# A change to a kernel

A Trainium2 kernel in Tile for eight cores. Each change is traced through the code before it is run; then its result is given, and at the end why.

## The inputs

From the reference program:

~~~python
D_MODEL = 1024
BATCH = 1
SEQ = 2048
DEPTH = 1
CHUNK = 64
LRU_WIDTH = 512
LRU_HEADS = 8
LRU_HEAD_DIM = LRU_WIDTH // LRU_HEADS
LRU_CONV_WIDTH = 4
LRU_C = 8.0
GMLP_WIDTH = 512
GMLP_GROUPS = 4
GMLP_GROUP_DIM = GMLP_WIDTH // GMLP_GROUPS
GMLP_BLOCK = 128
MIX_WIDTH = LRU_WIDTH + GMLP_WIDTH
IN_COLS = 2 * LRU_WIDTH + 2 * GMLP_WIDTH
D_FF = 3 * D_MODEL
FFN_CONV_WIDTH = 3
N_MOD = 6
EPS = 1e-6
kernel_name = "hybrid_rglru_gmlp_convffn_block"
_first_inputs = setup_float32
_narrow_inputs = setup_float32
~~~

The reference program's inputs, by name, type and shape, before any split over the cores:

~~~text
x: bfloat16 [1, 2048, 1024]
c: bfloat16 [1, 1024]
w_ada: bfloat16 [1, 1024, 6144]
b_ada: bfloat16 [1, 6144]
g_mix_pre: bfloat16 [1, 1024]
g_mix_post: bfloat16 [1, 1024]
w_in: bfloat16 [1, 1024, 2048]
conv_w: bfloat16 [1, 4, 512]
conv_b: bfloat16 [1, 512]
w_rgate: bfloat16 [1, 8, 64, 64]
b_rgate: bfloat16 [1, 8, 64]
w_igate: bfloat16 [1, 8, 64, 64]
b_igate: bfloat16 [1, 8, 64]
lru_a: bfloat16 [1, 512]
v_norm_g: bfloat16 [1, 512]
v_norm_b: bfloat16 [1, 512]
w_spatial: bfloat16 [1, 4, 128, 128]
b_spatial: bfloat16 [1, 4, 128]
g_lru_out: bfloat16 [1, 512]
g_gmlp_out: bfloat16 [1, 512]
w_out: bfloat16 [1, 1024, 1024]
g_ffn_pre: bfloat16 [1, 1024]
g_ffn_post: bfloat16 [1, 1024]
w_up: bfloat16 [1, 1024, 6144]
ffn_conv_w: bfloat16 [1, 3, 6144]
ffn_conv_b: bfloat16 [1, 6144]
w_down: bfloat16 [1, 3072, 1024]
~~~

## The kernel

This version passes the check below.

~~~python
import contextlib
from concourse import bass, mybir
from concourse.libnrt import (
    TRN2_NUM_CORES_PER_NODE,
    PhysicalAddress,
    get_dma_mask_from_physical,
    logical_to_physical_core_id,
)
from concourse.masks import make_identity
AF = mybir.ActivationFunctionType
OP = mybir.AluOpType
F32 = mybir.dt.float32
BF = mybir.dt.bfloat16
AX = mybir.AxisListType
ET = mybir.EngineType
EPS = 1e-6
ALL8 = ("core_a", "core_b", "hbm")
EARLY = 9
def input_shard_spec():
    return {"c": (None, ALL8), "w_ada": (None, ALL8, None)}
def kernel(tc, ins, outs):
    nc = tc.nc
    ins = {k: v[:] for k, v in ins.items()}
    out = outs[0][:][0]
    x = ins["x"][0]
    groups = [list(range(8))]
    w_in, w_out, w_up, w_down = (ins[k][0] for k in ("w_in", "w_out", "w_up", "w_down"))
    w_ada = ins["w_ada"][0]
    sync_dep = mybir.DependencyInfo(mybir.DependencyClass.Sync, mybir.DependencyReason.DATA)
    with (
        tc.sbuf_pool(name="const", bufs=1) as cp,
        tc.sbuf_pool(name="ring", bufs=8) as wp,
        tc.sbuf_pool(name="work", bufs=2) as tp,
        tc.psum_pool(name="ps", bufs=8) as pp,
        contextlib.ExitStack() as stack,
        tc.manual_schedule(engines={ET.PE, ET.Activation, ET.DVE, ET.Pool, ET.SP}),
    ):
        mp = stack.enter_context(tc.sbuf_pool(name="mid", bufs=1))
        def ps(shape=(128, 512), dt=F32):
            return pp.tile(list(shape), dt, tag="ps", name="ps")
        def rows(ap):
            return ap.flatten().rearrange("(r p) -> r p", p=128)
        V, A, P, T = nc.vector, nc.scalar, nc.gpsimd, nc.tensor
        flight = []
        def stream(dst, src, after=None):
            d = nc.sync.dma_start(out=dst, in_=src)
            if len(flight) >= 3:
                tc.add_manual_dep(d.ins, flight[-3], sync_dep, reason="bounded queue")
            if after is not None:
                tc.add_manual_dep(d.ins, after, sync_dep, reason="after a send")
            flight.append(d.ins.name)
        def kmaj(w, c0, after=None, nm="wk"):
            t = wp.tile([128, 8, 512], BF, tag="w", name=nm)
            src = w[:, c0 : c0 + 512].rearrange("(k p) c -> p k c", p=128)
            stream(t[:, 0:4, :], src[:, 0:4, :])
            stream(t[:, 4:8, :], src[:, 4:8, :], after)
            return t
        def rmaj(w, r0, after=None, nm="wr"):
            t = wp.tile([128, 4, 1024], BF, tag="w", name=nm)
            src = w[r0 : r0 + 512, :].rearrange("(k p) c -> p k c", p=128)
            stream(t[:, 0:2, :], src[:, 0:2, :])
            stream(t[:, 2:4, :], src[:, 2:4, :], after)
            return t
        ones = cp.tile([128, 512], BF, name="ones")
        V.memset(ones[:], 1.0)
        xb = cp.tile([128, 2, 1024], BF, name="xb")
        xh = mp.tile([4, 1024], BF, name="xh")
        spid = nc.sync.partition_id()
        xq = mp.tile([128, 32], BF, name="xq")
        x_halo_rows = x[bass.ds((spid * 256 + 2044) % 2048, 4), :]
        nc.sync.dma_start(out=xb[:, 1, :], in_=x[bass.ds(spid * 256 + 128, 128), :])
        nc.sync.dma_start(out=xq[:], in_=x_halo_rows.rearrange("r (a b) -> (r a) b", b=32))
        nc.sync.dma_start(out=xb[:, 0, :], in_=x[bass.ds(spid * 256, 128), :])
        nc.sync.dma_start(out=xh[:], in_=x_halo_rows)
        c_t = cp.tile([128, 1], BF, name="c_t")
        A.dma_start(out=c_t[:], in_=ins["c"].rearrange("a p -> p a"))
        ada01 = mp.tile([128, 2048], BF, tag="m4a", name="ada01")
        A.dma_start(out=ada01[:, 0:1024], in_=w_ada[:, 0:1024])
        A.dma_start(out=ada01[:, 1024:2048], in_=w_ada[:, 1024:2048])
        la = cp.tile([128, 4], BF, name="la")
        A.dma_start(out=la[:], in_=ins["lru_a"][0].rearrange("(b p) -> p b", p=128))
        dum = cp.tile([128, 1], F32, name="dum")
        A.activation(dum[:], ones[:, 0:1], AF.Tanh)
        def rowset(names, eng, nm):
            n = sum(k for _, k in names)
            t = mp.tile([n, 128], BF, name=nm)
            off, pos = {}, 0
            for name, k in names:
                eng.dma_start(out=t[pos : pos + k, :], in_=rows(ins[name]))
                off[name] = pos
                pos += k
            return t, off
        pE, offE = rowset(
            [("b_ada", 48), ("g_mix_pre", 8), ("conv_w", 16), ("conv_b", 4), ("b_rgate", 4), ("b_igate", 4)], P, "pE"
        )
        parts, everys = [], []
        for i, n in enumerate((16, 8, 24)):
            parts.append(cp.tile([128, n], F32, name=f"part{i}"))
            everys.append(cp.tile([128, 8, n], F32, name=f"every{i}"))
        class Gather:
            def __init__(self, dst, name):
                self.dst = dst
                self.ctx = tc.collective(replica_groups=groups, shared_outs=[dst], sems=1, stream=name)
                self.cc = self.ctx.__enter__()
            def send(self, src):
                cc = self.cc
                (recv,) = cc.sems
                inc = cc.remote_dma_broadcast_einops(self.dst, src, remote_sem=recv, repeat="R p f -> S p R f")
                cc.wait_inc(recv, inc, acquire=[self.dst])
                self.ctx.__exit__(None, None, None)
        x_mod0 = Gather(everys[0][:], "mod0")
        ident = cp.tile([128, 128], BF, name="ident")
        make_identity(nc, ident[:])
        mhalf = cp.tile([128, 2], F32, name="mhalf")
        V.memset(mhalf[:], -0.5)
        mrow = cp.tile([128, 8], F32, name="mrow")
        V.memset(mrow[:], 1.0)
        V.memset(mrow[:, 0:1], 0.0)
        cA = cp.tile([128, 4, 9], F32, name="cA")
        cH = cp.tile([128, 4, 9], F32, name="cH")
        V.memset(cA[:], 0.0)
        V.memset(cH[:], 0.0)
        hall = cp.tile([128, 9, 16], BF, name="hall")
        V.memset(hall[:, 0, :], 0.0)
        wg = []
        for nm in ("w_rgate", "w_igate"):
            t = cp.tile([128, 4, 128], BF, name="bd_" + nm)
            V.memset(t[:], 0.0)
            wg.append(t)
        blk = mp.tile([128, 4], F32, name="blk")
        V.memset(blk[:], 0.0)
        for r_ in range(4):
            V.memset(blk[r_ * 32 : r_ * 32 + 32, r_ : r_ + 1], 1.0)
        zeros = mp.tile([128, 256], F32, name="zeros")
        V.memset(zeros[:], 0.0)
        vpid = V.partition_id()
        maskrow = mp.tile([128, 259], BF, name="maskrow")
        V.memset(maskrow[:], 1.0)
        V.tensor_copy(out=maskrow[:, 0:3], in_=mrow[:, bass.ds(vpid, 1)].broadcast_to([128, 3]))
        def tiny(nm, n=1, p=128, bufs=2):
            return tp.tile([p, n], F32, tag=nm, name=nm, bufs=bufs)
        def pw(dst, src):
            n = src.shape[-1]
            P.tensor_tensor(out=dst, in0=src, in1=mhalf[: src.shape[0], 0:n], op=OP.pow)
        def keep_busy(n, w=512):
            pw_ = ps()
            for _ in range(n):
                T.matmul(pw_[:, 0:w], lhsT=ones[:, 0:128], rhs=ones[:, 0:w], start=True, stop=True)
        keep_busy(5)
        cth = cp.tile([128, 1], F32, name="cth")
        A.activation(cth[:], c_t[:], AF.Tanh, scale=0.5)
        chalf = cp.tile([128, 1], F32, name="chalf")
        V.tensor_scalar(out=chalf[:], in0=c_t[:], scalar1=0.5, scalar2=None, op0=OP.mult)
        cact = cp.tile([128, 1], BF, name="cact")
        V.scalar_tensor_tensor(out=cact[:], in0=cth[:], scalar=1.0, in1=chalf[:], op0=OP.add, op1=OP.mult)
        def mod_mm(pm, src, b0, b1):
            for b in range(b0, b1):
                T.matmul(pm[:, b : b + 1], lhsT=src[:, b * 128 : (b + 1) * 128], rhs=cact[:], start=True, stop=True)
        pm0 = ps((128, 16))
        mod_mm(pm0, ada01, 0, 8)
        keep_busy(3)
        mod_mm(pm0, ada01, 8, 16)
        keep_busy(1, 256)
        ab = cp.tile([128, 4], F32, name="ab")
        e = cp.tile([128, 4], F32, name="e")
        d = cp.tile([128, 4], F32, name="d")
        s = cp.tile([128, 4], F32, name="s")
        s2 = cp.tile([128, 4], F32, name="s2")
        acc = cp.tile([128, 4], F32, name="acc")
        relu = cp.tile([128, 4], F32, name="relu")
        sp = cp.tile([128, 4], F32, name="sp")
        sp2 = cp.tile([128, 4], F32, name="sp2")
        spm4 = cp.tile([128, 4], F32, name="spm4")
        def softplus():
            yield V.tensor_scalar(out=d[:], in0=e[:], scalar1=2.0, scalar2=None, op0=OP.add)
            yield V.reciprocal(out=d[:], in_=d[:])
            yield V.tensor_tensor(out=s[:], in0=e[:], in1=d[:], op=OP.mult)
            yield V.tensor_tensor(out=s2[:], in0=s[:], in1=s[:], op=OP.mult)
            yield V.tensor_scalar(out=acc[:], in0=s2[:], scalar1=1.0 / 13, scalar2=None, op0=OP.mult)
            for kk in (11, 9, 7, 5, 3):
                yield V.scalar_tensor_tensor(
                    out=acc[:], in0=acc[:], scalar=1.0 / kk, in1=s2[:], op0=OP.add, op1=OP.mult
                )
            yield V.tensor_scalar(
                out=relu[:], in0=la[:], scalar1=-1.0, scalar2=0.0, op0=OP.mult, op1=OP.max
            )
            yield V.scalar_tensor_tensor(out=acc[:], in0=acc[:], scalar=1.0, in1=s[:], op0=OP.add, op1=OP.mult)
            yield V.scalar_tensor_tensor(
                out=sp[:], in0=acc[:], scalar=2.0, in1=relu[:], op0=OP.mult, op1=OP.add
            )
            yield V.tensor_scalar(out=sp2[:], in0=sp[:], scalar1=2.0, scalar2=None, op0=OP.mult)
            yield V.tensor_scalar(out=spm4[:], in0=sp[:], scalar1=-4.0, scalar2=None, op0=OP.mult)
        soft = softplus()
        def step(n):
            for _ in range(n):
                next(soft, None)
        xn = mp.tile([128, 2, 1024], BF, tag="m4b", name="xn")
        scr = tp.tile([128, 1024], BF, tag="scq", name="scq")
        xhs = mp.tile([4, 1024], BF, name="xhs")
        xhq = mp.tile([128, 32], BF, name="xhq")
        sah, sch, rh = tiny("sah"), tiny("sch"), tiny("rh")
        sums = {t: (tiny("sa"), tiny("sb"), tiny("sc"), tiny("r")) for t in (1, 0)}
        rx = {}
        def stat_a(t):
            sa, sb, sc, r = sums[t]
            A.activation(scr[:, 0:512], xb[:, t, 0:512], AF.Square, accum_out=sa[:])
            V.scalar_tensor_tensor(
                out=scr[:, 512:1024], in0=xb[:, t, 512:1024], scalar=1.0, in1=xb[:, t, 512:1024],
                op0=OP.mult, op1=OP.mult, accum_out=sb[:],
            )
        def stat_b(t):
            sa, sb, sc, r = sums[t]
            V.tensor_scalar(out=sc[:], in0=sb[:], scalar1=sa[:], scalar2=1024 * EPS, op0=OP.add, op1=OP.add)
            pw(r[:], sc[:])
            rx[t] = r
        def xnorm(t):
            V.tensor_scalar(
                out=xn[:, t, :], in0=xb[:, t, :], scalar1=rx[t][:], scalar2=32.0, op0=OP.mult, op1=OP.mult
            )
        stat_a(1)
        A.activation(xhq[:], xq[:], AF.Square, accum_out=sah[:])
        pxh = ps((4, 1))
        T.matmul(pxh[:], lhsT=blk[:], rhs=sah[:], start=True, stop=True)
        keep_busy(3)
        stat_b(1)
        p0_copy = V.tensor_copy(out=parts[0][:], in_=pm0[:, 0:16]).ins.name
        V.tensor_scalar(out=sch[0:4], in0=pxh[:], scalar1=1024 * EPS, scalar2=None, op0=OP.add)
        pw(rh[0:4], sch[0:4])
        x_mod0.send(parts[0][:])
        x_mod1 = Gather(everys[1][:], "mod1")
        stat_a(0)
        A.activation(ab[:], la[:], AF.Abs)
        A.activation(e[:], ab[:], AF.Exp, scale=-1.0)
        xnorm(1)
        stat_b(0)
        V.tensor_scalar(out=xhs[:], in0=xh[:], scalar1=rh[0:4], scalar2=32.0, op0=OP.mult, op1=OP.mult)
        step(4)
        xnorm(0)
        cE = cp.tile([128, 84], F32, name="cE")
        ptE = ps((128, 84), BF)
        banks = [ps((128, 3, 260), BF) for _ in range(3)]
        def bank(k, lo, hi):
            return banks[k // 3][:, k % 3, lo:hi]
        def transp(t):
            for k in range(8):
                T.transpose(bank(k, 4 + t * 128, 132 + t * 128), xn[:, t, k * 128 : (k + 1) * 128], ident[:])
        transp(1)
        T.transpose(ptE[:], pE[:], ident[0:84, 0:84])
        A.copy(cE[:], ptE[:])
        for k in range(8):
            T.transpose(bank(k, 0, 4), xhs[:, k * 128 : (k + 1) * 128], ident[0:4, 0:4])
        sh1 = cp.tile([128, 16], F32, name="sh1")
        V.tensor_reduce(out=sh1[:], in_=everys[0][:].rearrange("p r f -> p f r"), axis=AX.X, op=OP.add)
        def colE(name, i=0, n=1):
            return cE[:, offE[name] + i : offE[name] + i + n]
        transp(0)
        dconv = mp.tile([128, 4, 4, 128], BF, name="dconv")
        def diag(b, eng):
            for k in range(4):
                w = colE("conv_w", 4 * k + b)
                if eng is V:
                    V.tensor_scalar(out=dconv[:, b, k, :], in0=ident[:], scalar1=w, scalar2=None, op0=OP.mult)
                else:
                    A.activation(dconv[:, b, k, :], ident[:], AF.Copy, scale=w)
        S1 = cp.tile([128, 8], F32, name="S1")
        step(1)
        V.tensor_tensor(out=sh1[:], in0=sh1[:], in1=colE("b_ada", 0, 16), op=OP.add)
        step(1)
        V.scalar_tensor_tensor(
            out=S1[:], in0=sh1[:, 8:16], scalar=1.0, in1=colE("g_mix_pre", 0, 8), op0=OP.add, op1=OP.mult
        )
        hT = mp.tile([128, 8, 288], BF, name="hT")
        def modulate(eng, dst, src, k, S, sh):
            if eng is V:
                V.tensor_scalar(
                    out=dst, in0=src, scalar1=S[:, k : k + 1], scalar2=sh[:, k : k + 1], op0=OP.mult, op1=OP.add
                )
            else:
                A.activation(dst, src, AF.Identity, scale=S[:, k : k + 1], bias=sh[:, k : k + 1])
        KORD = (0, 3, 1, 2, 4, 5, 6, 7)
        for k in KORD:
            modulate(A if k // 3 == 1 else V, hT[:, k, 28:288], bank(k, 0, 260), k, S1, sh1)
            step(k // 3 != 1)
        step(20)
        diag(0, A)
        diag(1, A)
        diag(2, V)
        win = {}
        t = wp.tile([128, 8, 512], BF, tag="w", name="win0")
        src0 = w_in[:, 0:512].rearrange("(k p) c -> p k c", p=128)
        stream(t[:, 0:4, :], src0[:, 0:4, :])
        stream(t[:, 4:6, :], src0[:, 4:6, :], p0_copy)
        stream(t[:, 6:8, :], src0[:, 6:8, :])
        win[0] = t
        for i, nm in enumerate(("w_rgate", "w_igate")):
            wv = ins[nm][0].rearrange("(b two) i j -> two i b j", two=2)
            for h in range(2):
                nc.sync.dma_start(out=wg[i][h * 64 : h * 64 + 64, :, h * 64 : h * 64 + 64], in_=wv[h])
        ada2 = mp.tile([128, 1024], BF, name="ada2")
        stream(ada2[:], w_ada[:, 2048:3072])
        win[3] = kmaj(w_in, 1536, None, "win3")
        win[2] = kmaj(w_in, 1024, None, "win2")
        win[1] = kmaj(w_in, 512, None, "win1")
        wout = {}
        wout[0] = rmaj(w_out, 0, None, "wout0")
        wsp = mp.tile([128, 4, 128], BF, name="wsp")
        P.dma_start(out=wsp[:], in_=ins["w_spatial"][0].rearrange("g i j -> i g j"))
        vnb = mp.tile([128, 512], BF, name="vnb")
        P.dma_start(out=vnb[:], in_=ins["v_norm_b"].broadcast_to([128, 512]))
        bsp = mp.tile([1, 512], BF, name="bsp")
        P.dma_start(out=bsp[:], in_=ins["b_spatial"].rearrange("a g i -> a (g i)"))
        pL, offL = rowset(
            [("g_mix_post", 8), ("g_ffn_pre", 8), ("g_ffn_post", 8), ("g_lru_out", 4), ("g_gmlp_out", 4),
             ("v_norm_g", 4)], P, "pL",
        )
        pb = mp.tile([96, 128], BF, name="pb")
        pc = mp.tile([96, 128], BF, name="pc")
        fcw = rows(ins["ffn_conv_w"])
        P.dma_start(out=pb[:], in_=fcw[0:96, :])
        P.dma_start(out=pc[0:48, :], in_=fcw[96:144, :])
        P.dma_start(out=pc[48:96, :], in_=rows(ins["ffn_conv_b"]))
        av = mp.tile([128, 4, 256], F32, name="av")
        qv = mp.tile([128, 4, 256], F32, name="qv")
        hl = mp.tile([128, 4, 256], F32, name="hl")
        Ac = mp.tile([128, 4, 256], F32, name="Ac")
        carry = cp.tile([128, 2, 4], F32, name="carry")
        pz, zbs, pxs, xcbs, pgs, tis = {}, {}, {}, {}, {}, {}
        def z_mm(b, lo=0, hi=8):
            if lo == 0:
                pz[b] = ps((128, 259))
            for k in KORD[lo:hi]:
                T.matmul(
                    pz[b][:], lhsT=win[0][:, k, b * 128 : (b + 1) * 128], rhs=hT[:, k, 29:288],
                    start=(k == 0), stop=(k == 7),
                )
        def z_out(b):
            zbs[b] = tp.tile([128, 259], BF, tag="zb", name="zb", bufs=3)
            V.tensor_tensor(out=zbs[b][:], in0=pz[b][:], in1=maskrow[:], op=OP.mult)
        def conv_mm(b):
            pxs[b] = ps((128, 256))
            for k in range(4):
                T.matmul(
                    pxs[b][:], lhsT=dconv[:, b, k, :], rhs=zbs[b][:, k : k + 256], start=(k == 0), stop=(k == 3)
                )
        def conv_out(b):
            xcbs[b] = tp.tile([128, 256], BF, tag="xcb", name="xcb", bufs=4)
            V.tensor_scalar(out=xcbs[b][:], in0=pxs[b][:], scalar1=colE("conv_b", b), scalar2=None, op0=OP.add)
        def gates_mm(b):
            pgs[b] = ps((128, 2, 256))
            for i in range(2):
                row = offE[("b_rgate", "b_igate")[i]] + b
                T.matmul(
                    pgs[b][:, i, :], lhsT=pE[:], rhs=ident[0:84, row : row + 1].broadcast_to([84, 256]),
                    start=True, stop=False,
                )
                T.matmul(pgs[b][:, i, :], lhsT=wg[i][:, b, :], rhs=xcbs[b][:], start=False, stop=True)
        def gate_act(b):
            tri = tp.tile([128, 2, 256], F32, tag="tri", name="tri")
            A.activation(tri[:], pgs[b][:], AF.Tanh, scale=0.5)
            A.activation(av[:, b, :], tri[:, 0, :], AF.Exp, scale=spm4[:, b : b + 1], bias=spm4[:, b : b + 1])
            A.activation(qv[:, b, :], tri[:, 0, :], AF.Tanh, scale=sp2[:, b : b + 1], bias=sp2[:, b : b + 1])
            tis[b] = tri
        def gate_in(b):
            ti = tis[b][:, 1, :]
            P.tensor_tensor(out=ti, in0=ti, in1=xcbs[b][:], op=OP.mult)
            P.tensor_tensor(out=hl[:, b, :], in0=ti, in1=xcbs[b][:], op=OP.add)
        def gate_vec(b):
            V.scalar_tensor_tensor(
                out=hl[:, b, :], in0=av[:, b, :], scalar=1.0, in1=hl[:, b, :], op0=OP.add, op1=OP.mult
            )
        def decay_scan(b):
            V.tensor_tensor_scan(
                out=Ac[:, b, :], data0=av[:, b, :], data1=zeros[:], initial=1.0, op0=OP.mult, op1=OP.add
            )
        uT = mp.tile([128, 2, 4, 128], BF, name="uT")
        gT = mp.tile([128, 2, 4, 128], BF, name="gT")
        vn = mp.tile([128, 2, 512], BF, name="vn")
        pv, pu, pg = {}, {}, {}
        def v_mm(t, k0=0, k1=8):
            if k0 == 0:
                pv[t] = ps()
            for k in range(k0, k1):
                T.matmul(
                    pv[t][:], lhsT=hT[:, k, 32 + t * 128 : 160 + t * 128], rhs=win[3][:, k, :],
                    start=(k == 0), stop=(k == 7),
                )
        def c_mm(dst, t, w, b0=0, b1=4):
            if b0 == 0:
                dst[t] = ps((128, 4, 128))
            for b in range(b0, b1):
                for k in range(8):
                    T.matmul(
                        dst[t][:, b, :], lhsT=w[:, k, b * 128 : (b + 1) * 128],
                        rhs=hT[:, k, 32 + t * 128 : 160 + t * 128], start=(k == 0), stop=(k == 7),
                    )
        def colL(name, i=0, n=1):
            return cL[:, offL[name] + i : offL[name] + i + n]
        wsT = mp.tile([128, 4, 128], BF, name="wsT")
        Tb = mp.tile([128, 4, 128], F32, name="Tb")
        cL = cp.tile([128, 36], F32, name="cL")
        fcol = cp.tile([128, 192], F32, name="fcol")
        call = cp.tile([128, 8, 8], F32, name="call")
        gcs = {}
        def mod_cols(i, b0, n, name):
            m = cp.tile([128, n], F32, name=name)
            V.tensor_reduce(out=m[:], in_=everys[i][:].rearrange("p r f -> p f r"), axis=AX.X, op=OP.add)
            V.tensor_tensor(out=m[:], in0=m[:], in1=colE("b_ada", b0, n), op=OP.add)
            return m
        def gate_cols(nm, m):
            gcs[nm] = cp.tile([128, 8], BF, name="gc" + nm)
            V.scalar_tensor_tensor(
                out=gcs[nm][:], in0=m, scalar=32.0, in1=colL(nm, 0, 8), op0=OP.mult, op1=OP.mult
            )
        def gate_rows(nm, G):
            for half in range(2):
                pG = ps()
                for k in range(4):
                    kk = half * 4 + k
                    T.matmul(
                        pG[:, k * 128 : (k + 1) * 128], lhsT=gcs[nm][:, kk : kk + 1].broadcast_to([128, 128]),
                        rhs=ident[:], start=True, stop=True,
                    )
                A.copy(G[:, half * 512 : (half + 1) * 512], pG[:])
        z_mm(0, 0, 4)
        z_mm(1, 0, 4)
        z_mm(0, 4, 8)
        z_mm(1, 4, 8)
        z_out(0)
        z_mm(2, 0, 4)
        z_out(1)
        conv_mm(0)
        conv_mm(1)
        conv_out(0)
        z_mm(2, 4, 8)
        conv_out(1)
        gates_mm(0)
        gate_act(0)
        z_out(2)
        gate_in(0)
        gates_mm(1)
        gate_act(1)
        diag(3, V)
        z_mm(3, 0, 4)
        conv_mm(2)
        conv_out(2)
        z_mm(3, 4, 8)
        z_out(3)
        decay_scan(0)
        pm1 = ps((128, 8))
        mod_mm(pm1, ada2, 0, 8)
        V.tensor_copy(out=parts[1][:], in_=pm1[:, 0:8])
        x_mod1.send(parts[1][:])
        x_carry = Gather(call[:], "carry")
        gate_in(1)
        gates_mm(2)
        gate_act(2)
        conv_mm(3)
        conv_out(3)
        v_mm(1, 0, 4)
        gate_in(2)
        gates_mm(3)
        gate_act(3)
        gate_in(3)
        ptA = ps((128, 740), BF)
        T.transpose(ptA[:, 0:36], pL[:], ident[0:36, 0:36])
        T.transpose(ptA[:, 36:132], pb[:], ident[0:96, 0:96])
        T.transpose(ptA[:, 132:228], pc[:], ident[0:96, 0:96])
        for g in range(4):
            T.transpose(ptA[:, 228 + g * 128 : 356 + g * 128], wsp[:, g, :], ident[:])
        v_mm(1, 4, 8)
        gate_vec(0)
        decay_scan(1)
        gate_vec(1)
        decay_scan(2)
        gate_vec(2)
        decay_scan(3)
        gate_vec(3)
        V.tensor_copy(out=carry[:, 0, :], in_=Ac[:, :, 255])
        V.tensor_copy(out=cL[:], in_=ptA[:, 0:36])
        for b0, b1 in ((0, 1), (1, 2), (2, 4)):
            A.activation(qv[:, b0:b1, :], qv[:, b0:b1, :], AF.Sqrt, scale=0.25)
        A.copy(wsT[:].rearrange("p a b -> p (a b)"), ptA[:, 228:740])
        A.copy(fcol[:], ptA[:, 36:228])
        c_mm(pu, 1, win[2])
        def bx(b):
            (P if b > 1 else V).tensor_tensor(out=hl[:, b, :], in0=hl[:, b, :], in1=qv[:, b, :], op=OP.mult)
        def state_scan(b):
            V.tensor_tensor_scan(
                out=hl[:, b, :], data0=av[:, b, :], data1=hl[:, b, :], initial=0.0, op0=OP.mult, op1=OP.add
            )
        md1 = mod_cols(1, 16, 8, "md1")
        gate_cols("g_mix_post", md1[:])
        bx(2)
        bx(3)
        bx(0)
        bx(1)
        P.memset(wsT[64:128, :, 0:64], 0.0)
        for b in range(4):
            state_scan(b)
        h_copy = V.tensor_copy(out=carry[:, 1, :], in_=hl[:, :, 255]).ins.name
        c_mm(pg, 1, win[1])
        pT = ps((128, 4, 128))
        for g in range(4):
            T.matmul(pT[:, g, :], lhsT=vnb[:, g * 128 : (g + 1) * 128], rhs=wsT[:, g, :], start=True, stop=False)
            T.matmul(pT[:, g, :], lhsT=ones[0:1, 0:128], rhs=bsp[:, g * 128 : (g + 1) * 128], start=False, stop=True)
        v_mm(0)
        c_mm(pg, 0, win[1], 0, 2)
        gv, mv, rvs = {}, {}, {}
        def v_gelu(t):
            gv[t] = tp.tile([128, 512], F32, tag="gv", name="gv")
            A.activation(gv[t][:], pv[t][:], AF.Gelu_apprx_tanh)
        def v_stats(t):
            st = tp.tile([128, 6], F32, tag="st", name="st")
            V.bn_stats(out=st[:], in_=gv[t][:])
            yield
            mv[t] = tp.tile([128, 2], F32, tag="mv", name="mv")
            V.bn_aggr(out=mv[t][:], in_=st[:])
            yield
            ve = tiny("ve")
            V.tensor_scalar(out=ve[:], in0=mv[t][:, 1:2], scalar1=EPS, scalar2=None, op0=OP.add)
            rvs[t] = tiny("rv")
            pw(rvs[t][:], ve[:])
            yield
        def v_norm(t):
            V.tensor_scalar(
                out=vn[:, t, :], in0=gv[t][:], scalar1=mv[t][:, 0:1], scalar2=rvs[t][:], op0=OP.subtract, op1=OP.mult
            )
        yb = mp.tile([128, 8, 2, 128], BF, tag="m4b", name="yb")
        ysq = mp.tile([128, 8, 2, 128], BF, tag="m4a", name="ysq")
        hin = cp.tile([128, 4], F32, name="hin")
        sms = {}
        def gmlp_mm(t):
            sms[t] = ps((128, 4, 128))
            for g in range(4):
                T.matmul(
                    sms[t][:, g, :], lhsT=vn[:, t, g * 128 : (g + 1) * 128], rhs=wsT[:, g, :], start=True, stop=True
                )
        def gmlp(t):
            sm = tp.tile([128, 4, 128], BF, tag="h", name="sm")
            for g in range(4):
                V.scalar_tensor_tensor(
                    out=sm[:, g, :], in0=sms[t][:, g, :], scalar=colL("v_norm_g", g), in1=Tb[:, g, :],
                    op0=OP.mult, op1=OP.add,
                )
                if g == 1:
                    yield
            yield
            V.tensor_tensor(out=yb[:, 4:8, t, :], in0=sm[:], in1=uT[:, t], op=OP.mult)
            A.activation(ysq[:, 4:8, t, :], yb[:, 4:8, t, :], AF.Square)
            yield
        def lru_out(t):
            h = tp.tile([128, 4, 128], BF, tag="h", name="h")
            for b in range(4):
                V.scalar_tensor_tensor(
                    out=h[:, b, :], in0=Ac[:, b, t * 128 : t * 128 + 128], scalar=hin[:, b : b + 1],
                    in1=hl[:, b, t * 128 : t * 128 + 128], op0=OP.mult, op1=OP.add,
                )
                if b == 2:
                    yield
            yield
            (V, P)[t == 0].tensor_tensor(out=yb[:, 0:4, t, :], in0=h[:], in1=gT[:, t], op=OP.mult)
            A.activation(ysq[:, 0:4, t, :], yb[:, 0:4, t, :], AF.Square)
            yield
        x_carry.send(carry[:].rearrange("p a b -> p (a b)"))
        x_mod2 = Gather(everys[2][:], "mod2")
        wout[1] = wp.tile([128, 4, 1024], BF, tag="w", name="wout1")
        src1 = w_out[512:1024, :].rearrange("(k p) c -> p k c", p=128)
        stream(wout[1][:, 0:2, :], src1[:, 0:2, :], h_copy)
        stream(wout[1][:, 2:4, :], src1[:, 2:4, :])
        ada35 = wp.tile([128, 3072], BF, tag="w", name="ada35")
        stream(ada35[:], w_ada[:, 3072:6144])
        wup = {}
        for j in range(6):
            for q in range(2):
                wup[j, q] = kmaj(w_up, q * 3072 + j * 512, None, "wup")
        wdn = [rmaj(w_down, j * 512, None, "wdn") for j in range(6)]
        def row_scale(eng, part, b):
            g = colL(("g_lru_out", "g_gmlp_out")[part], b)
            if eng is V:
                V.tensor_scalar(out=wout[part][:, b, :], in0=wout[part][:, b, :], scalar1=g, scalar2=None, op0=OP.mult)
            else:
                A.activation(wout[part][:, b, :], wout[part][:, b, :], AF.Copy, scale=g)
        v_gelu(1)
        list(v_stats(1))
        row_scale(A, 0, 0)
        A.activation(gT[:, 1], pg[1][:], AF.Gelu_apprx_tanh)
        A.activation(uT[:, 1], pu[1][:], AF.Gelu_apprx_tanh)
        row_scale(A, 0, 1)
        row_scale(A, 0, 2)
        A.copy(Tb[:], pT[:])
        G1 = cp.tile([128, 1024], BF, name="G1")
        cS = cp.tile([128, 4, 9], F32, name="cS")
        V.tensor_copy(out=cA[:, :, 1:9], in_=call[:, :, 0:4].rearrange("p r b -> p b r"))
        V.tensor_copy(out=cH[:, :, 1:9], in_=call[:, :, 4:8].rearrange("p r b -> p b r"))
        def fl(t):
            return t[:].rearrange("p b r -> p (b r)")
        V.tensor_tensor_scan(out=fl(cS), data0=fl(cA), data1=fl(cH), initial=0.0, op0=OP.mult, op1=OP.add)
        V.tensor_copy(out=hin[:].unsqueeze(2), in_=cS[:, :, bass.ds(vpid, 1)])
        list(lru_out(1))
        v_norm(1)
        x2 = cp.tile([128, 2, 1024], F32, name="x2")
        xn2 = cp.tile([128, 2, 1024], BF, name="xn2")
        h2T = cp.tile([128, 8, 288], BF, name="h2T")
        wo = {}
        def wo_mm(t, part):
            if t not in wo:
                wo[t] = (ps((128, 2)), {})
            pss, banks_ = wo[t]
            for half in range(2):
                p_ = ps()
                for b in range(4):
                    T.matmul(
                        p_[:], lhsT=yb[:, part * 4 + b, t, :],
                        rhs=wout[part][:, b, half * 512 : half * 512 + 512], start=(b == 0), stop=(b == 3),
                    )
                banks_[part, half] = p_
                if half == 0:
                    for b in range(4):
                        T.matmul(
                            pss[:, part : part + 1], lhsT=ysq[:, part * 4 + b, t, :], rhs=ones[:, 0:1],
                            start=(b == 0), stop=(b == 3),
                        )
        H = (slice(0, 512), slice(512, 1024))
        dgs = {}
        def wo_norm(t, G, p0, p1):
            pss, banks_ = wo[t]
            yo = tp.tile([128, 1024], BF, tag="yob", name="yo")
            yq = tp.tile([128, 1024], BF, tag="yq", name="yq")
            ss = tiny("ss", 2)
            rys = {}
            def ry_of(part):
                ssy, rys[part] = tiny(f"ssy{part}"), tiny(f"ry{part}")
                V.tensor_scalar(
                    out=ssy[:], in0=pss[:, part : part + 1], scalar1=1.0 / 512, scalar2=EPS, op0=OP.mult, op1=OP.add
                )
                pw(rys[part][:], ssy[:])
            ry_of(p0)
            yield
            for half in range(2):
                A.activation(yo[:, H[half]], banks_[p0, half][:], AF.Copy, scale=rys[p0][:])
            yield
            ry_of(p1)
            yield
            for half in range(2):
                V.scalar_tensor_tensor(
                    out=yo[:, H[half]], in0=banks_[p1, half][:], scalar=rys[p1][:], in1=yo[:, H[half]],
                    op0=OP.mult, op1=OP.add,
                )
            yield
            for half in range(2):
                sc_ = tp.tile([128, 512], BF, tag="sc_", name="sc_")
                if half == 0:
                    A.activation(sc_[:], yo[:, H[half]], AF.Square, accum_out=ss[:, half : half + 1])
                else:
                    V.scalar_tensor_tensor(
                        out=sc_[:], in0=yo[:, H[half]], scalar=1.0, in1=yo[:, H[half]], op0=OP.mult, op1=OP.mult,
                        accum_out=ss[:, half : half + 1],
                    )
            yield
            s1, ro = tiny("s1"), tiny("ro")
            V.tensor_scalar(
                out=s1[:], in0=ss[:, 0:1], scalar1=ss[:, 1:2], scalar2=1024 * EPS, op0=OP.add, op1=OP.add
            )
            pw(ro[:], s1[:])
            for half in range(2):
                V.tensor_tensor(out=yq[:, H[half]], in0=yo[:, H[half]], in1=G[:, H[half]], op=OP.mult)
            yield
            ss3 = tiny("ss3", 2)
            scq = tp.tile([128, 1024], BF, tag="scq", name="scq")
            for half in range(2):
                V.scalar_tensor_tensor(
                    out=x2[:, t, H[half]], in0=yq[:, H[half]], scalar=ro[:], in1=xb[:, t, H[half]],
                    op0=OP.mult, op1=OP.add,
                )
            yield
            for half in range(2):
                if half == 0:
                    A.activation(scq[:, H[half]], x2[:, t, H[half]], AF.Square, accum_out=ss3[:, half : half + 1])
                else:
                    V.scalar_tensor_tensor(
                        out=scq[:, H[half]], in0=x2[:, t, H[half]], scalar=1.0, in1=x2[:, t, H[half]],
                        op0=OP.mult, op1=OP.mult, accum_out=ss3[:, half : half + 1],
                    )
            yield
            s3, r2 = tiny("s3"), tiny("r2")
            V.tensor_scalar(
                out=s3[:], in0=ss3[:, 0:1], scalar1=ss3[:, 1:2], scalar2=1024 * EPS, op0=OP.add, op1=OP.add
            )
            pw(r2[:], s3[:])
            for half in range(2):
                A.copy(xn2[:, t, H[half]], x2[:, t, H[half]])
            yield
            dgs[t] = tp.tile([128, 128], BF, tag="dg", name="dg")
            V.tensor_scalar(
                out=dgs[t][:], in0=ident[:], scalar1=r2[:], scalar2=32.0, op0=OP.mult, op1=OP.mult
            )
            yield
        def h2(t):
            for half in range(2):
                bank_ = ps((128, 4, 128))
                for k in range(4):
                    kk = half * 4 + k
                    T.matmul(
                        bank_[:, k, :], lhsT=xn2[:, t, kk * 128 : (kk + 1) * 128], rhs=dgs[t][:], start=True, stop=True
                    )
                for k in range(4):
                    kk = half * 4 + k
                    modulate((V, A)[half], h2T[:, kk, 32 + t * 128 : 160 + t * 128], bank_[:, k, :], kk, S2, sh2)
        gmlp_mm(1)
        row_scale(V, 0, 3)
        gate_rows("g_mix_post", G1)
        wo_mm(1, 0)
        n1 = wo_norm(1, G1, 0, 1)
        v_gelu(0)
        list(gmlp(1))
        next(n1)
        next(n1)
        for b in range(4):
            row_scale(V, 1, b)
        wo_mm(1, 1)
        st0 = v_stats(0)
        next(st0)
        next(n1)
        next(st0)
        lru0 = lru_out(0)
        next(lru0)
        next(st0)
        pm2 = ps((128, 24))
        mod_mm(pm2, ada35, 0, 24)
        c_mm(pg, 0, win[1], 2, 4)
        next(n1)
        next(n1)
        V.tensor_copy(out=parts[2][:], in_=pm2[:, 0:24])
        x_mod2.send(parts[2][:])
        x_halo = Gather(hall[:, 1:9, :], "halo")
        A.activation(gT[:, 0], pg[0][:], AF.Gelu_apprx_tanh)
        c_mm(pu, 0, win[2])
        next(n1)
        next(lru0)
        next(n1)
        next(n1)
        next(lru0, None)
        next(n1)
        A.activation(uT[:, 0], pu[0][:], AF.Gelu_apprx_tanh)
        keep_busy(2)
        wo_mm(0, 0)
        md = mod_cols(2, 24, 24, "md")
        S2 = cp.tile([128, 8], F32, name="S2")
        V.scalar_tensor_tensor(
            out=S2[:], in0=md[:, 8:16], scalar=1.0, in1=colL("g_ffn_pre", 0, 8), op0=OP.add, op1=OP.mult
        )
        sh2 = md[:, 0:8]
        next(n1)
        v_norm(0)
        h2(1)
        gmlp_mm(0)
        gm0 = gmlp(0)
        hs_ = cp.tile([128, 8, 2], BF, name="hs_")
        V.tensor_copy(out=hs_[:], in_=h2T[:, :, 286:288])
        x_halo.send(hs_[:].rearrange("p a b -> p (a b)"))
        list(gm0)
        n0 = wo_norm(0, G1, 0, 1)
        next(n0)
        act = cp.tile([128, 24, 256], BF, name="act")
        ub = cp.tile([128, EARLY, 2, 258], BF, name="ub")
        def up_mm(f, q, c0, n):
            pf = ps((128, n))
            for k in (0, 4, 1, 5, 2, 6, 3, 7):
                T.matmul(
                    pf[:], lhsT=wup[f // 4, q][:, k, (f % 4) * 128 : (f % 4 + 1) * 128],
                    rhs=h2T[:, k, 30 + c0 : 30 + c0 + n], start=(k == 0), stop=(k == 7),
                )
            return pf
        def up_keep(f, c0, n):
            for q in range(2):
                pf = up_mm(f, q, c0, n)
                A.copy(ub[:, f, q, c0 : c0 + n], pf[:])
        def taps(f, srcs, own=None, rest=False):
            halves = []
            for q in range(2):
                fb = q * 24 + f
                u = srcs[q]
                cv = own[q] if own else tp.tile([128, 256], F32, tag=f"cv{q}", name="cv")
                A.activation(
                    cv[:], u[:, 2:258], AF.Identity, scale=fcol[:, 96 + fb : 97 + fb],
                    bias=fcol[:, 144 + fb : 145 + fb],
                )
                co = own[2 + q] if own else tp.tile([128, 256], BF, tag=f"co{q}", name="co")
                def tap(eng, dst, j):
                    w = fcol[:, j * 48 + fb : j * 48 + fb + 1]
                    if eng is V:
                        V.scalar_tensor_tensor(
                            out=dst[:], in0=u[:, j : j + 256], scalar=w, in1=cv[:], op0=OP.mult, op1=OP.add
                        )
                    else:
                        pr = own[5 + j]
                        P.tensor_tensor(out=pr[:], in0=u[:, j : j + 256], in1=w.broadcast_to([128, 256]), op=OP.mult)
                        P.tensor_tensor(out=dst[:], in0=pr[:], in1=cv[:], op=OP.add)
                eng = P if own and q and not rest else V
                tap(eng, cv, 1)
                tap(eng, co, 0)
                halves.append(co)
            def finish():
                ge = own[4] if own else tp.tile([128, 256], BF, tag="ge", name="ge")
                A.activation(ge[:], halves[0][:], AF.Gelu_apprx_tanh)
                (V if rest else P).tensor_tensor(out=act[:, f, :], in0=ge[:], in1=halves[1][:], op=OP.mult)
            return finish
        for f in range(EARLY):
            up_keep(f, 130, 128)
            if f != 1:
                next(n0, None)
            if f == 1:
                wo_mm(0, 1)
            if f == 2:
                next(n0)
                next(n0)
                gate_cols("g_ffn_post", md[:, 16:24])
            if f == EARLY - 2:
                for _ in n0:
                    pass
                h2(0)
                V.tensor_copy(
                    out=h2T[:, :, 30:32],
                    in_=hall[:, bass.ds(vpid, 1), :].rearrange("p r (k c) -> p (r k) c", k=8),
                )
        for f in range(EARLY):
            up_keep(f, 0, 130)
        stack.close()
        lp = stack.enter_context(tc.sbuf_pool(name="late", bufs=1, reuse_waits="tile"))
        PIECES = [[(0, 512), (512, 512)], [(0, 256), (256, 256), (512, 512)]]
        near, mid, far = (0, 1), (3, 4, 5), (2, 6)
        GROUPS = [[(p_, w) for p_ in range(len(PIECES[t])) for w in (near, mid, far)] for t in range(2)]
        GROUPS[1][-1:] = [(2, (2,)), (2, (6,))]
        gats = [
            [lp.tile([128, len(w), PIECES[t][p_][1]], BF, name=f"gat{t}_{k}") for k, (p_, w) in enumerate(GROUPS[t])]
            for t in range(2)
        ]
        fos = [
            [lp.tile([128, n], BF, name=f"fo{t}_{p_}") for p_, (_, n) in enumerate(PIECES[t])] for t in range(2)
        ]
        G2 = lp.tile([128, 1024], BF, name="G2")
        yof = [lp.tile([128, 1024], F32, name=f"yof{t}") for t in range(2)]
        gate_rows("g_ffn_post", G2)
        own_ = [lp.tile([128, 256], d_, name=f"own{i}") for i, d_ in enumerate((F32, F32, BF, BF, BF, F32, F32))]
        pend = None
        kept = list(range(EARLY))
        for i, f in enumerate(range(EARLY, 24)):
            todo = [taps(f, [up_mm(f, q, 0, 258) for q in range(2)])]
            if kept and i % 2 == 0 and i < 11:
                g = kept.pop(0)
                todo.append(taps(g, [ub[:, g, q, :] for q in range(2)], own_))
            for p_ in pend or ():
                p_()
            pend = todo
        for p_ in pend:
            p_()
        def kept_rest():
            for g in kept:
                taps(g, [ub[:, g, q, :] for q in range(2)], own_, True)()
            sq_ = tiny("sq_")
            A.activation(sq_[:], G2[:, 0:1], AF.Square)
            A.activation(sq_[:], sq_[:], AF.Sqrt)
        chunks = [(0, 512), (512, 384), (896, 128)]
        FORD = list(range(EARLY, 24)) + list(range(EARLY))
        LATE = 24 - EARLY
        def down(t):
            pd = [ps((128, n)) for _, n in chunks]
            def mm(i, fs):
                c0, n = chunks[i]
                for f in fs:
                    T.matmul(
                        pd[i][:], lhsT=act[:, f, t * 128 : t * 128 + 128], rhs=wdn[f // 4][:, f % 4, c0 : c0 + n],
                        start=(f == FORD[0]), stop=(f == FORD[-1]),
                    )
            if t == 0:
                for f in FORD[:LATE]:
                    for i in range(3):
                        mm(i, [f])
                kept_rest()
                for f in FORD[LATE:]:
                    for i in range(3):
                        mm(i, [f])
            else:
                for i in range(3):
                    mm(i, FORD)
            return pd
        def final(t, pd, send=None):
            yo = yof[t]
            ss = tiny("ssf", 3)
            for i, (c0, n) in enumerate(chunks):
                sc_ = tp.tile([128, 512], BF, tag="sc_", name="sc_")
                A.activation(sc_[:, 0:n], pd[i][:], AF.Square, accum_out=ss[:, i : i + 1])
                V.tensor_tensor(out=yo[:, c0 : c0 + n], in0=pd[i][:], in1=G2[:, c0 : c0 + n], op=OP.mult)
                if i == 1:
                    sab = tiny("sab")
                    V.tensor_scalar(
                        out=sab[:], in0=ss[:, 0:1], scalar1=ss[:, 1:2], scalar2=1024 * EPS, op0=OP.add, op1=OP.add
                    )
            s1, ro = tiny("s1"), tiny("ro")
            A.activation(s1[:], ss[:, 2:3], AF.Sqrt, bias=sab[:])
            V.reciprocal(out=ro[:], in_=s1[:])
            for p_, (c0, n) in enumerate(PIECES[t]):
                V.scalar_tensor_tensor(
                    out=fos[t][p_][:], in0=yo[:, c0 : c0 + n], scalar=ro[:], in1=x2[:, t, c0 : c0 + n],
                    op0=OP.mult, op1=OP.add,
                )
        def open_gather(t):
            ctx = tc.collective(
                replica_groups=groups, shared_outs=[g_[:] for g_ in gats[t]], sems=len(GROUPS[t]), stream=f"gather{t}"
            )
            return ctx, ctx.__enter__()
        def gather(t, ctx, cc):
            ov = out.rearrange("(r t p) d -> t p r d", r=8, p=128)[t]
            queues = (nc.sync, nc.sync, nc.sync) if t == 0 else (nc.sync, nc.scalar, nc.gpsimd)
            for arm in tc.SwitchCoreId([ET.Pool, ET.SP, ET.Activation][: 2 + t], n=512):
                rank = arm.logical % 8
                if rank == 0:
                    for p_, (c0, n) in enumerate(PIECES[t]):
                        queues[2].dma_start(out=ov[:, 0, c0 : c0 + n], in_=fos[t][p_][:])
                    cc.wait_entry_barrier(synchronizes=[g_[:] for g_ in gats[t]])
                    for (p_, who), g_, sem in zip(GROUPS[t], gats[t], cc.sems):
                        c0, n = PIECES[t][p_]
                        cc.wait_inc(sem, 8 * len(who), acquire=[g_[:]])
                        d_ = 4 if who == far else 1
                        for j, m in ((0, len(who)),):
                            r0 = who[j] + 1
                            queues[who != near].dma_start(
                                out=ov[:, r0 : r0 + (m - 1) * d_ + 1 : d_, c0 : c0 + n], in_=g_[:, j : j + m, :]
                            )
                else:
                    phys0 = logical_to_physical_core_id(
                        (arm.logical - rank) % TRN2_NUM_CORES_PER_NODE, arm.node_id_4, trn_type="TRN2"
                    )
                    mask_ = get_dma_mask_from_physical(arm.pa.phys, phys0)
                    eng = [e_ for e_ in range(16) if mask_ >> e_ & 1]
                    assert len(eng) >= 8
                    pa0 = PhysicalAddress.from_phys(phys0, node_id=arm.node_id_4)
                    for k, (p_, who) in enumerate(GROUPS[t]):
                        if rank - 1 in who:
                            cc.remote_dma(
                                gats[t][k][:, who.index(rank - 1), :], fos[t][p_][:], remote_sem=cc.sems[k],
                                pid=pa0.pnc, routing_id=pa0.rid, dma_engine_mask=sum(1 << e_ for e_ in eng[:8]),
                            )
            ctx.__exit__(None, None, None)
        for t in range(2):
            opened = open_gather(t)
            pd = down(t)
            final(t, pd)
            gather(t, *opened)
~~~

## The check

Each version is built for the chip and then run in the instruction-level simulator with its race detector on. The run must end, and the outputs must be finite and agree with the reference within bounds. A version can fail by a data race, a semaphore race, a deadlock, NaN or inf, wrong values, a read of memory that it has not written, or a refusal by the build. The simulator fills memory that was never written with NaN and refuses most reads of bytes that still belong to an earlier tile. Tile gives a tile its slot at its first write; tiles of one tag take their slots in the order in which the code first writes them, while other ready work may be reordered; a deadlock over slots is found when the kernel is built.

## Change 1, to the kernel above

~~~diff
--- before.py
+++ after.py
@@ -234,7 +234,7 @@
         xnorm(1)
         stat_b(0)
         V.tensor_scalar(out=xhs[:], in0=xh[:], scalar1=rh[0:4], scalar2=32.0, op0=OP.mult, op1=OP.mult)
-        step(4)
+        step(1)
         xnorm(0)
         cE = cp.tile([128, 84], F32, name="cE")
         ptE = ps((128, 84), BF)
@@ -244,9 +244,9 @@
         def transp(t):
             for k in range(8):
                 T.transpose(bank(k, 4 + t * 128, 132 + t * 128), xn[:, t, k * 128 : (k + 1) * 128], ident[:])
-        transp(1)
         T.transpose(ptE[:], pE[:], ident[0:84, 0:84])
         A.copy(cE[:], ptE[:])
+        transp(1)
         for k in range(8):
             T.transpose(bank(k, 0, 4), xhs[:, k * 128 : (k + 1) * 128], ident[0:4, 0:4])
         sh1 = cp.tile([128, 16], F32, name="sh1")
@@ -280,11 +280,10 @@
         KORD = (0, 3, 1, 2, 4, 5, 6, 7)
         for k in KORD:
             modulate(A if k // 3 == 1 else V, hT[:, k, 28:288], bank(k, 0, 260), k, S1, sh1)
-            step(k // 3 != 1)
-        step(20)
         diag(0, A)
-        diag(1, A)
-        diag(2, V)
+        diag(1, V)
+        diag(2, A)
+        diag(3, A)
         win = {}
         t = wp.tile([128, 8, 512], BF, tag="w", name="win0")
         src0 = w_in[:, 0:512].rearrange("(k p) c -> p k c", p=128)
@@ -345,14 +344,18 @@
         def conv_out(b):
             xcbs[b] = tp.tile([128, 256], BF, tag="xcb", name="xcb", bufs=4)
             V.tensor_scalar(out=xcbs[b][:], in0=pxs[b][:], scalar1=colE("conv_b", b), scalar2=None, op0=OP.add)
-        def gates_mm(b):
-            pgs[b] = ps((128, 2, 256))
+        def bias_mm(b, i):
+            if i == 0:
+                pgs[b] = ps((128, 2, 256))
+            row = offE[("b_rgate", "b_igate")[i]] + b
+            T.matmul(
+                pgs[b][:, i, :], lhsT=pE[:], rhs=ident[0:84, row : row + 1].broadcast_to([84, 256]),
+                start=True, stop=False,
+            )
+        def gates_mm(b, biased=False):
             for i in range(2):
-                row = offE[("b_rgate", "b_igate")[i]] + b
-                T.matmul(
-                    pgs[b][:, i, :], lhsT=pE[:], rhs=ident[0:84, row : row + 1].broadcast_to([84, 256]),
-                    start=True, stop=False,
-                )
+                if not biased:
+                    bias_mm(b, i)
                 T.matmul(pgs[b][:, i, :], lhsT=wg[i][:, b, :], rhs=xcbs[b][:], start=False, stop=True)
         def gate_act(b):
             tri = tp.tile([128, 2, 256], F32, tag="tri", name="tri")
@@ -421,46 +424,50 @@
                         rhs=ident[:], start=True, stop=True,
                     )
                 A.copy(G[:, half * 512 : (half + 1) * 512], pG[:])
-        z_mm(0, 0, 4)
-        z_mm(1, 0, 4)
-        z_mm(0, 4, 8)
-        z_mm(1, 4, 8)
+        for k in range(8):
+            z_mm(0, k, k + 1)
+            z_mm(1, k, k + 1)
         z_out(0)
         z_mm(2, 0, 4)
         z_out(1)
+        step(2)
         conv_mm(0)
         conv_mm(1)
+        step(1)
         conv_out(0)
-        z_mm(2, 4, 8)
+        step(1)
+        z_mm(2, 4, 6)
         conv_out(1)
         gates_mm(0)
+        step(20)
         gate_act(0)
-        z_out(2)
+        z_mm(2, 6, 8)
         gate_in(0)
         gates_mm(1)
         gate_act(1)
-        diag(3, V)
+        z_out(2)
         z_mm(3, 0, 4)
         conv_mm(2)
+        z_mm(3, 4, 8)
         conv_out(2)
-        z_mm(3, 4, 8)
         z_out(3)
         decay_scan(0)
+        gates_mm(2)
+        gate_in(1)
+        gate_act(2)
+        conv_mm(3)
+        conv_out(3)
         pm1 = ps((128, 8))
         mod_mm(pm1, ada2, 0, 8)
         V.tensor_copy(out=parts[1][:], in_=pm1[:, 0:8])
         x_mod1.send(parts[1][:])
         x_carry = Gather(call[:], "carry")
-        gate_in(1)
-        gates_mm(2)
-        gate_act(2)
-        conv_mm(3)
-        conv_out(3)
-        v_mm(1, 0, 4)
-        gate_in(2)
+        v_mm(1, 0, 1)
         gates_mm(3)
         gate_act(3)
+        gate_in(2)
         gate_in(3)
+        v_mm(1, 1, 4)
         ptA = ps((128, 740), BF)
         T.transpose(ptA[:, 0:36], pL[:], ident[0:36, 0:36])
         T.transpose(ptA[:, 36:132], pb[:], ident[0:96, 0:96])
~~~

### Trace

1. The hunks in order.
- `step(4)` becomes `step(1)` before `xnorm(0)`: only the softplus generator's position on V moves.
- `transp(1)` moves below the `ptE` transpose and `A.copy(cE[:], ptE[:])`: this changes the first-write order of four tiles of tag `ps`.
- `step(k // 3 != 1)` and `step(20)` leave the modulate area. `diag(1)` goes to V, `diag(2)` and `diag(3)` go to A, touching `dconv[:, 1..3]`.
- `gates_mm` is split into `bias_mm` and the gate matmul, touching `pgs[b]`.
- The main sequence is reordered: `z_mm` in single-k calls, the steps placed among the convs, and `z_out(2)`, `gates_mm(2)`, `gate_in(1)`, `gate_act(2)`, `conv_mm(3)`, `conv_out(3)`, the mod1 send, `v_mm(1)`, `gate_act(3)`, `gate_in(2)` moved. This touches tags `ps`, `zb`, `xcb`, `tri` and the place of the mod1 collective.

2. Softplus: is `spm4` written before its first reader? The yields are d, d, s, s2, acc (5), five loop trips (10), relu (11), acc (12), sp (13), sp2 (14), spm4 (15). New advances are `step(1)`, then the two unchanged `step(1)` calls around `sh1` and `S1` (3), then `step(2)` (5), `step(1)` (6), `step(1)` (7), and `step(20)` for the remaining eight; `next(soft, None)` absorbs the extra calls. `step(20)` stands above `gate_act(0)`, whose Exp reads `spm4[:, b : b + 1]` and whose Tanh reads `sp2`. The first yield reads `e`, written by `A.activation(e[:], ab[:], AF.Exp, scale=-1.0)` above the first `step(1)`. The order of the chain itself is unchanged.

3. Does `cE` still get its bytes, and can the new transpose order block? `ptE` is written by `T.transpose(ptE[:], pE[:], ident[0:84, 0:84])`, with `pE` loaded by Pool DMAs traced far above and `ident` built above. The copy follows, and each `colE` call comes later. PE now waits for the `pE` loads before `transp(1)`; those loads depend on nothing from PE, so only time is at stake.

4. `ps` has eight slots. First writes in order: keep_busy(5) 1, `pm0` 2, keep_busy 3, keep_busy 4, `pxh` 5, keep_busy 6, `ptE` 7, `banks[0]` 8, `banks[1]` 9, `banks[2]` 10. Taken in rotation, 9 needs tile 1 and 10 needs `pm0`. `pm0` is read by `p0_copy`, on V before `xnorm(1)`, so it is not behind `transp(1)`. No cycle forms.

5. The rotation goes on: `pz0` 11, `pz1` 12, `pz2` 13, `px0` 14, `px1` 15, `pgs0` 16, `pgs1` 17, `pz3` 18, `px2` 19, `pgs2` 20, `px3` 21, `pm1` 22, `pv1` 23, `pgs3` 24, `ptA` 25, `pu1` 26.
- 15 needs `ptE`: freed by the copy on A.
- 16 to 18 need `banks`: freed by the modulates, which the z matmuls already await through `hT`.
- 19 needs `pz0`, 20 `pz1`, 21 `pz2`: freed by `z_out(0)`, `z_out(1)`, `z_out(2)`, all written above the tile that takes the slot.
- 22 and 23 need `px0`, `px1`: freed by `conv_out(0)`, `conv_out(1)`.
- 24 needs `pgs0`, 25 `pgs1`: freed by `gate_act(0)` and `gate_act(1)`.
- 26 needs `pz3`: `z_out(3)`.
Every release precedes its taker in the code.

6. Accumulation flags. In `z_mm(0, k, k + 1)` the argument indexes `KORD`: trip 0 gives k=0, `lo == 0` allocates, and start is true; trip 3 gives k=2 with neither flag; trip 7 gives k=7 with stop. `z_mm(1, ...)` alternates, but `pz[0]` and `pz[1]` are separate tiles, hence separate banks. `pz[2]` runs as KORD[0:4], [4:6] = 4, 5, and [6:8] = 6, 7, with conv and gate matmuls between; do their start flags clear its bits? The Trainium skill's PSUM page limits the clear to the output's own 2 KiB bank and quadrants, and two live tiles do not share a bank. `z_mm(3)` around `conv_mm(2)` closes the same way.

7. `gates_mm(b)` with `biased=False` calls `bias_mm(b, 0)`, which allocates `pgs[b]` and starts half 0, then the gate matmul stops half 0; then `bias_mm(b, 1)` starts half 1. The second start clears the bits of half 0, whose sum is already finished, and data stays. No call passes `biased=True`, so neither bias matmul is lost. `row` is computed from the same `offE`.

8. `dconv`. `diag(1, V)` uses `tensor_scalar` with a [128,1] column from `cE` in SBUF; `diag(2, A)` and `diag(3, A)` use Copy with `scale=w`, a per-partition pointer that the ScalarE page allows. All four blocks are written before `conv_mm(0)`, and `conv_mm(3)` reads block 3 much later.

9. In-order queues: can V, PE and A wait in a ring?
V: `z_out(0)`, `z_out(1)`, steps, `conv_out(0)`, step, `conv_out(1)`, steps, `z_out(2)`, `conv_out(2)`, `z_out(3)`, `decay_scan(0)`, `conv_out(3)`, the copy of `pm1`.
PE: z0 and z1, z2 first half, conv0, conv1, z2 (4, 5), gates0, z2 (6, 7), gates1, z3 half, conv2, z3 rest, gates2, conv3, pm1, v, gates3, v, `ptA`.
`z_out(2)` needs z2 (6, 7), behind gates0, which needs `conv_out(0)`, earlier on V. `conv_out(2)` needs conv2, which needs `z_out(2)`, earlier. `z_out(3)` needs the rest of z3, whose PE predecessors need only `z_out(2)`. `decay_scan(0)` needs `av[:, 0]` from `gate_act(0)`, which needs gates0 and the earlier `step(20)`. gates2 needs `conv_out(2)`; conv3 needs `z_out(3)`. Each edge points backward.

10. Rotating SBUF tags. `zb` has three slots: `zbs[3]` takes that of `zbs[0]`, last read by `conv_mm(0)`, earlier. `xcb` has four slots for four tiles. `tri` has two: `gate_act(2)` needs `gate_in(0)` finished, and it is above. The risk is `gate_act(3)`, now above `gate_in(2)`: it takes the slot of tile 1, so is `gate_in(1)` above it? Yes, just before `gate_act(2)`. The two live tiles then are 2 and 3, both consumed afterwards.

11. The mod1 exchange. `parts[1]` is copied from `pm1` after `conv_out(3)`; `ada2` comes through an unchanged stream. Could Pool hold up the send? `gate_in(1)` is now in front of it and needs only `gate_act(1)` and `xcbs[1]`, neither behind the send. `gate_in(2)` and `gate_in(3)` follow it, and the send's inputs need neither. If the receive wait sits on Pool, the peers run the same order and send first. The builder's engine for that wait is not printed. The order of collectives, mod1 then carry, is kept.

12. Later readers: `gate_vec(0..3)` reads `hl` after all four `gate_in` calls. `v_mm(1, 0, 1)`, `v_mm(1, 1, 4)`, then the existing `v_mm(1, 4, 8)` cover k 0 to 7 with one allocation, one start and one stop.

13. Weighing: no fault was found; values are the same sums, and buffers keep their sizes. The riskiest new access is the write of the fourth `tri` tile before `gate_in(2)`; it is closed by `gate_in(1)` standing above `gate_act(2)`. The version is expected to pass.

Verdict before the run: it passes the check (chance of passing: 92 in 100).

### Result

The version passed the check.

## Why change 1 passed

A near version read memory that it had not written, or went out of bounds:

~~~text
concourse.bass_interp.WorkerFailure: Worker process crashed during simulation: 1 (exit code 1), 2 (exit code 1), 3 (exit code 1), 4 (exit code 1), 5 (exit code 1), 6 (exit code 1), 7 (exit code 1), 8 (exit code 1)
Worker 1 raised RuntimeError: Attempt to read data for sbuf tensor spm4_224 (id: 44) accessed memory that's uninitialized
(The other workers' errors are in this exception's `raised`, and on stderr.)
~~~

From that version to this one:

~~~diff
--- before.py
+++ after.py
@@ -440,7 +440,7 @@
         conv_out(1)
         gates_mm(0)
+        step(20)
         gate_act(0)
         z_mm(2, 6, 8)
-        step(20)
         gate_in(0)
         gates_mm(1)
~~~

The riskiest point is when `spm4` and `sp2` get their bytes. The change removes `step(k // 3 != 1)` and the early `step(20)`, so the softplus generator now finishes later, among the convolutions and the gates.

The generator has 15 yields, the last of which writes `spm4`. Before the gates the calls are `step(1)`, two more `step(1)`, `step(2)`, `step(1)` and `step(1)`: 7 yields in all. `sp2` (yield 14) and `spm4` (yield 15) are then still unwritten.

`gate_act(0)` reads them in `scale=spm4[:, b : b + 1], bias=spm4[:, b : b + 1]` and `scale=sp2[:, b : b + 1]`. In this version `step(20)` stands between `gates_mm(0)` and `gate_act(0)`, so the remaining 8 yields are traced first and the reads depend on those writes.

The near version differs only in having `step(20)` after `gate_act(0)` and `z_mm(2, 6, 8)`. Its run stopped because `spm4_224` "accessed memory that's uninitialized". A read written above its tile's only write has no earlier write to wait for. The rule rests on the code's order and the message. The original kernel was protected by its `step(20)` in the modulate area, far above `gate_act(0)`. The pass settles nothing about the chip.

The trace in hindsight. The forecast was right. Step 2 decided it: its count of 15 yields, 7 before `step(20)` and 8 left recounts correctly, and it names the line the near version moves.

Step 9 is false in "whose PE predecessors need only `z_out(2)`": `gates_mm(1)` also stands before the rest of z3 and needs `conv_out(1)`. That too is earlier on V, so the conclusion holds.

Step 13 ranks the `tri` slot as riskiest; the near run shows the `spm4` read was a real risk too. Steps 4 and 5 assume slots "taken in rotation", a guess about the builder. Step 11 leaves the receive wait open; by default `cc.wait_inc` executes nothing and holds no engine, so Pool is not held there.

To carry over. When a change moves or splits calls that advance a generator of instructions, count its yields up to the first reader of each tile it writes, and check that the writing yield is traced above that reader.
